# A change to a kernel

A Trainium2 kernel in Tile. Each change is traced through the code before it is run; then its result is given, and at the end why.

## The inputs

From the reference program:

~~~python
D_MODEL = 1024
BATCH = 1
SEQ = 1024
DEPTH = 2
N_MIXERS = 4
ROPE_THETA = 500000.0
Q_BLOCK = 128
LN_EPS = 1e-5
RMS_EPS = 1e-6
MAX_POS_OFFSET = 4096
DIFF_HEADS = 8
DIFF_HEAD_DIM = 64
FOX_HEADS = 16
FOX_HEAD_DIM = 64
MLA_HEADS = 16
MLA_NOPE = 64
MLA_ROPE = 32
MLA_V = 64
MLA_Q_RANK = 384
MLA_KV_RANK = 256
MOBA_HEADS = 16
MOBA_HEAD_DIM = 64
MOBA_BLOCK = 256
MOBA_TOPK = 3
MOBA_Q_CHUNK = 32
PARTIAL_ROT = 64 // 4
D_FF = 2816
CONV_WIDTH = 3
DEEPNORM_ALPHA = (2 * DEPTH) ** 0.25
DEEPNORM_BETA = (8 * DEPTH) ** -0.25
kernel_name = 'hybrid_interleaved_diff_fox_mla_moba_convffn'
~~~

The reference program's inputs, by name, type and shape:

~~~text
x: float32 [1, 1024, 1024]
positions: int32 [1, 1024]
diff_w_qkv: float32 [1, 1024, 3072]
diff_lambda_q1: float32 [1, 64]
diff_lambda_k1: float32 [1, 64]
diff_lambda_q2: float32 [1, 64]
diff_lambda_k2: float32 [1, 64]
diff_subln_g: float32 [1, 128]
diff_w_o: float32 [1, 1024, 1024]
fox_w_in: float32 [1, 1024, 3088]
fox_b_f: float32 [1, 16]
fox_w_o: float32 [1, 1024, 1024]
mla_w_down: float32 [0, 1024, 672]
mla_q_norm_g: float32 [0, 384]
mla_kv_norm_g: float32 [0, 256]
mla_w_uq: float32 [0, 384, 1536]
mla_w_ukv: float32 [0, 256, 2048]
mla_w_o: float32 [0, 1024, 1024]
moba_w_qkv: float32 [0, 1024, 3072]
moba_w_o: float32 [0, 1024, 1024]
ffn_w_in: float32 [2, 1024, 5632]
ffn_conv_w: float32 [2, 3, 2816]
ffn_conv_b: float32 [2, 2816]
ffn_w_out: float32 [2, 2816, 1024]
ln1_g: float32 [2, 1024]
ln1_b: float32 [2, 1024]
ln2_g: float32 [2, 1024]
ln2_b: float32 [2, 1024]
~~~

## The kernel

This version passes the check below. Parts that the changes do not touch are left out, as marked.

~~~python
import math
from contextlib import ExitStack
from itertools import chain
from functools import partial
import numpy as np
import concourse.bass as bass
from concourse import mybir
F32 = mybir.dt.float32
F32R = mybir.dt.float32r
BF16 = mybir.dt.bfloat16
I32 = mybir.dt.int32
AF = mybir.ActivationFunctionType
ALU = mybir.AluOpType
AX = mybir.AxisListType
PSUM = bass.MemoryType.PSUM
DRAM = bass.MemoryType.DRAM
P = 128
S = 1024
D = 1024
KT = D // P
NP = 8
FF = 2816
NF = FF // P
DH = 64
ALPHA = math.sqrt(2.0)
LN_EPS = 1e-5
RMS_EPS = 1e-6
LAM_INIT = 0.2
BIG = 3.0e38
ROPE_THETA = 500000.0
# ... lines 31 to 38 stand in the diff
LAG, VLAG, W_C = 1, 0, (6, 6)
FL = 1
TR = ((0, 1), (2, 3, 4), (5, 6, 7), ())
PIN = 1
PSF, PSN, PN17 = (0,), 3, 0
PN1, PN2, PN3 = 256, 0, 256
PF = (0, 0, 0, 0)
S2, S3 = 1, 1
# ... lines 47 to 53 stand in the diff
        self.tc, self.nc = tc, tc.nc
        self.i, self.out = ins, out
        pool = lambda **k: ctx.enter_context(tc.tile_pool(**k))
        self.cp = pool(name="const", bufs=1)
        self.xp = pool(name="act", bufs=16)
        self.wp = pool(name="wgt", bufs=3)
        self.qp = pool(name="qkv", bufs=7)
        self.tp = pool(name="tmp", bufs=4)
        self.pp = pool(name="prob", bufs=5)
        self.tt = pool(name="probT", bufs=3)
        self.lp = pool(name="bcast", bufs=2)
        self.sp = pool(name="small", bufs=8)
        self.ps = pool(name="psS", bufs=2, space=PSUM)
        self.pm = pool(name="psM", bufs=4, space=PSUM)
        self.dr = pool(name="scr", bufs=1, space=DRAM)
        self.nid, self.late = 0, None
    def nm(self, s):
        self.nid += 1
        return f"{s}_{self.nid}"
    def small(self, w=1, tag="sm", bufs=8):
        return self.sp.tile([P, w], F32, tag=f"{tag}{w}", name=self.nm(tag), bufs=bufs)
    def tmp(self, dt=F32, pool=None, tag="t", **k):
        return (pool or self.tp).tile([P, 1024], dt, tag=tag, name=self.nm(tag), **k)
    def split(self, hi, lo, src, scale=None, pin=False):
        nc = self.nc
        i = nc.scalar.activation(hi, src, AF.Copy, scale=1.0 if scale is None else scale)
        if pin:
            self.tc.keep_in_program_order(i)
        if scale is None:
            nc.vector.tensor_tensor(lo, src, hi.bitcast(F32), op=ALU.subtract)
        else:
            nc.vector.scalar_tensor_tensor(
                lo, src, scale, hi.bitcast(F32), op0=ALU.mult, op1=ALU.subtract)
    def mm3(self, out, wh, wl, xh, xl, start, stop, onto=False):
        mm = partial(self.nc.tensor.matmul, skip_group_check=onto)
        mm(out, wh, xh, start=start, stop=False)
        mm(out, wh, xl, start=False, stop=False)
        mm(out, wl, xh, start=False, stop=stop)
    def weight(self, src):
        return self.cut(self.fetch(src))
    def fetch(self, src):
        st = self.wp.tile([P, 1024], F32, tag="wst", name=self.nm("wst"), bufs=2)
        self.nc.sync.dma_start(st, src)
        return st
    def cut(self, st, alt=None, pin=False):
        if alt:
# ... lines 100 to 144 left out
    def lam_exp(self):
        nc, d = self.nc, self.lamd
        self.tc.keep_in_program_order(nc.scalar.activation(d, d, AF.Exp))
# ... lines 148 to 223 left out
    def split_q(self, l, par, src, scale, sl, lo, pin=False):
        a, b = par[0][:, sl], par[1][:, sl]
        self.split(a, lo, src, scale, pin)
# ... lines 227 to 242 left out
    def step(self):
        next(self.fill, None)
# ... lines 245 to 252 left out
    def ahead(self, i):
# ... lines 254 to 260 left out
        st = [self.wp.tile([P, 1024], F32, tag="wst", name=self.nm("wst"), bufs=2) for _ in range(2)]
        for s in range(2):
            self.w[s] = [self.wp.tile([P, 1024], F32R, tag=t, name=self.nm(t)) for t in ("wh", "wl")]
        for n in range(2):
            for s in range(2):
                ns = slice(n * 512, n * 512 + 512)
                nc.sync.dma_start(st[s][:, ns], self.slabs[s][:, ns])
                self.split(*[t[:, ns] for t in self.w[s]], st[s][:, ns])
                self.load_x(0, (4 * n + 2 * s,))
        self.rope_tables()
        for n in range(2):
            self.raw[4 + 2 * n, 1] = self.tmp(pool=self.wp, tag="wst", bufs=2)
        self.load_x(1)
    def first_pair_rotary(self, t):
        H, lo, hi = KT // 2, slice(0, 512), slice(512, 1024)
        dst = [self.tmp() for s in range(2)]
        self.xh, self.xl = {}, {}
        with self.tc.tile_critical(no_gpsimd_drain=True):
            self.nc.scalar.preload_act_table_set("trig_and_small")
        self.rope_angles()
        pt = lambda: self.tmp(pool=self.tt, tag="pt")
        self.raw = {(0, 0): pt(), (2, 0): self.tmp(pool=self.pp, tag="p"), (0, 1): pt(), (2, 1): pt()}
        self.first_loads()
        self.consts()
        self.rt = self.lp.tile([P, 1024], F32, tag="lg", name="rt")
        self.lam()
        pool = self.nc.gpsimd.dma_start
        sync = lambda *a: self.tc.keep_in_program_order(self.nc.sync.dma_start(*a))
        x, wv, B = self.i["xT"], self.i["wv0"], {}
        tiles = [self.qp.tile([P, 1024], F32, tag="q1", name=self.nm("vw")) for _ in range(7)] + [self.tmp()]
        pick = lambda kt, c: [self.raw[kt + n, c][:, ns] for n in (0, 2) for ns in (lo, hi)]
        s1, s2, s3 = pick(4, 1), pick(0, 0), pick(0, 1)
        c12 = [self.tmp(pool=self.pp, tag="p") for _ in range(4)]
        hold = t[5:7] + [self.tp.tile([P, 1024], F32R, tag="of", name=self.nm("vs"), bufs=1)]
        def weights(c):
            for r, ns in ((1, lo), (2, hi)):
                for k in range(H):
                    B[r, c, k] = tiles[4 * c - 4 + k][:, ns]
                    sync(B[r, c, k], wv[r * H - H + k][:, c * 512 - 512:c * 512])
        weights(1)
        weights(2)
        for n in (0, 2):
            a11, a21, a22 = self.raw[n, 0], self.raw[n, 1], self.raw[4 + n, 1]
            for d, y, z in ((a22, a21, a22), (a21, a21, a11), (a11, a11, a22)):
                self.nc.vector.tensor_tensor(d, y, z, op=ALU.add)
        steps = self.value_steps(0, B, (s1, s2, s3), lambda k: pool(s2[k], x[:, H + k, lo], accum_op=ALU.add),
                                 c12, hold)
        r = {"t": self.rt}
        for c in range(2):
# ... lines 310 to 315 stand in the diff
        for c in range(2):
            for j in range(2):
                self.after(V_ROT[c] - V_GA, self.gather, dst, r, c, j)
            self.after(V_ROT[c], self.turn, dst, r, c)
            for j in range(2):
                self.after(V_CUT[c], self.halves, dst, t, c, j)
        steps.run(4)
        steps.drains()
        steps.run(-4)
        self.ahead(2)
        steps.run(-2)
        self.load_values(0, 0, t)
        self.ahead(3)
        self.ready(2)
        steps.run(-1)
        self.ready(3)
        steps.run()
    def project_rotary(self, p, t):
        dst, r, i = [None] * 2, {"t": self.rt}, 2 * p
        for n, (s, c) in enumerate(((0, 0), (1, 0), (0, 1), (1, 1))):
            if n % 2:
                self.ahead(i + 2 + n // 2)
                self.after(5, self.ready, i + 2 + n // 2, True)
            if p == NP - 1 and n > 1:
                self.out_ahead(0, n - 2)
            ps = self.mbank()
            yield from self.dense_steps(ps, *self.w[i + s], c)
            if c == 0:
                dst[s] = self.tmp()
            self.after(D_EV, self.result, 0, p, s, c, ps, dst[s], t)
            self.after(D_EV + (5 if n == 0 else 1), self.gather, dst, r, c, s)
            if s == 1:
                self.after(D_ROT[c], self.turn, dst, r, c)
                for j in range(2):
                    self.after(D_CUT[c][j], self.halves, dst, t, c, j)
            if c:
                del self.w[i + s]
    def first_pair(self, l, t):
        H, lo, hi = KT // 2, slice(0, 512), slice(512, 1024)
        nc = self.nc
        sync, pool = nc.sync.dma_start, nc.gpsimd.dma_start
        for i in range(2):
            self.w[i] = self.weight(self.slabs[i])
        B, wv = {}, self.i["wv1"]
        def weights(c, tiles):
# ... lines 361 to 367 left out
        hold = t[5:7] + [self.tp.tile([P, 1024], F32R, tag="of", name=self.nm("vs"), bufs=1)]
# ... lines 369 to 371 left out
        steps = self.value_steps(l, B, (s1, s2, s3), lambda k: add(s2[k], H + k, 0), c12, hold)
        weights(1, [self.qp.tile([P, 1024], F32, tag="q0", name=self.nm("vw")) for _ in range(H)])
        for k in range(H):
            y = self.tmp(pool=self.wp, tag="wst", bufs=2) if k < 2 else self.tmp(pool=self.tt, tag="pt")
# ... lines 376 to 391 left out
        for n in range(H):
            steps.run(n + 1)
# ... lines 394 to 401 left out
        steps.drains()
        s2 += [y[:, ns] for y in (self.tmp(pool=self.tt, tag="pt"), self.tmp()) for ns in (lo, hi)]
# ... lines 404 to 406 left out
        steps.run(-4)
        self.ahead(2)
        steps.run(-2)
        self.load_values(l, 0, t)
        self.ahead(3)
        tb = self.forget_base()
        self.ready(2)
        steps.run(-1)
        self.forget_sums(t, tb)
        self.ready(3)
        steps.run()
    def value_steps(self, l, B, sums, fourth, c12, hold):
# ... lines 419 to 422 left out
        self.vv = [self.dr.tile([NP, P, KT, P], F32, name=f"vv{l}{f}") for f in range(2)]
# ... lines 424 to 429 left out
        def make(m, k):
            nonlocal n_s
            if m == 5:
                sub(B[1, 1, k], B[1, 1, k], B[1, 2, k])
            elif m == 6:
                neg(B[1, 1, k], B[1, 1, k], B[2, 2, k])
            elif m == 7:
                sub(B[1, 2, k], B[2, 2, k], B[1, 2, k])
            elif m == 4:
                neg(B[2, 1, k], B[1, 1, k], B[2, 1, k])
            w = B[{1: (1, 1), 2: (2, 1), 5: (1, 1), 6: (1, 1), 7: (1, 2), 3: (2, 2), 4: (2, 1)}[m] + (k,)]
            if m in plain:
                kt, c = plain[m]
                x = self.xh[kt + k, c], self.xl[kt + k, c]
            else:
                t = self.qtile(1 - l) if m == 3 and k in (1, 2) else hold[2 if m == 3 else n_s % len(hold)]
                n_s += 1
                x = t[:, lo], t[:, hi]
                self.split(*x, {5: s1, 7: s3, 6: s2, 3: s2}[m][k], pin=True)
                if m == 6:
                    fourth(k)
            self.flip = not self.flip
            bt = self.wp.tile([P, 1024], F32R, tag="wh" if self.flip else "wl", name=self.nm("wo"))
            self.split(bt[:, lo], bt[:, hi], w, pin=True)
            ops[m, k] = x, bt
        def product(m, ks):
            more = m in onto
            if ks[0] == 0:
                if more:
                    banks[m] = banks[onto[m]]
                elif m == 1:
# ... lines 461 to 464 left out
            for j in range(4):
                js = slice(j * P, j * P + P)
                for k in ks:
# ... lines 468 to 471 left out
                if ks[-1] == H - 1 and m != 1 and j:
                    drain(m, j - 1)
            for k in ks:
# ... lines 475 to 477 left out
        def parts(c, f, j, src, scale=None, t=None):
            if t is None:
                t = self.tt.tile([P, 1024], F32R, tag="pt", name=self.nm("vo"))
            u = t.rearrange("p (a b d) -> p a b d", a=n_h, b=2)
            self.split(u[:, :, 0], u[:, :, 1], one(src), scale)
            nc.sync.dma_start(self.vv[f][:, :, 4 * c + j].rearrange("a p d -> p a d"),
                              t.bitcast(F32).rearrange("p (a d) -> p a d", a=8))
        def drain(m, j):
# ... lines 486 to 488 left out
            elif m == 5:
                nc.scalar.copy(t[:, hi], b)
            elif m == 2:
# ... lines 492 to 496 left out
            elif m == 4:
                parts(1, 0, j, b, -1.0, self.qtile(1 - l) if j > 1 else None)
            elif m == 3:
# ... lines 500 to 505 left out
        return Steps([(1, (k,)) for k in range(H)] + [
            (m, ks) for ms in ((2,), (5, 6), (7,), (4,), (3,)) for ks in ((0,), (1,), (2, 3)) for m in ms],
            make, product, drain, len(hold))
# ... lines 509 to 511 left out
    def project(self, l, p, t):
        i = 2 * p
        for n, (s, c) in enumerate([(s, c) for s in range(2) for c in range(2)]):
            if n % 2:
                self.ahead(i + 2 + n // 2)
            else:
                self.after(W_CUT, self.ready, i + 1 + n // 2, True)
            if s and p == NP - 1:
# ... lines 520 to 522 left out
            self.after(D_EV, self.result, l, p, s, c, ps, None, t)
            if c:
                del self.w[i + s]
    def result(self, l, p, s, c, ps, dst, t, pin=False):
        sl = slice(c * 512, c * 512 + 512)
        if dst is not None:
            i = self.nc.scalar.activation(dst[:, sl], ps, AF.Copy, scale=-DH ** -0.5 if s == 0 else 1.0)
            if pin:
                self.tc.keep_in_program_order(i)
        elif s == 0:
# ... lines 533 to 560 left out
            for h in range(2):
                rows = 64 * j + 32 * h
                nc.sync.dma_start(x[48:80, c * 512 + h * 256:c * 512 + h * 256 + 256], r2[rows:rows + 32])
    def scores(self, l, q, kd, kl, h, qt):
        nc = self.nc
        r, rows = (0, slice(0, 66)) if l else (64 * h, slice(0, P))
        qz = self.qz[h][self.nz[h] % 2]
        self.nz[h] += 1
        nc.gpsimd.tensor_copy(qz[r:r + 64, :], q[r:r + 64, qt * P:qt * P + P])
        ln = (qt + 1) * P
        edge = 384 if ln == 640 else 512
        sb = self.sbank()[:, 512 - edge:]
        for ks in (slice(0, min(edge, ln)), slice(edge, ln)):
            if ks.start < ln:
                nc.tensor.matmul(sb[:, ks], q[:, qt * P:qt * P + P], kd[:, ks], start=True, stop=False)
                nc.tensor.matmul(sb[:, ks], qz[rows], kl[rows, ks], start=False, stop=True)
        mn = self.small(tag="nm")
        nc.vector.tensor_tensor_reduce(sb[:, :ln], sb[:, :ln], self.mask[:, S - ln:], 1.0, BIG,
                                       ALU.add, ALU.min, mn)
        return sb, ln, mn
    def diff_jobs(self, p, t):
        jobs = []
        for g, n in ((0, 4), (4, 4)) if p < NP - 2 else ((0, 4), (4, 2), (6, 2)) if p < NP - 1 else PAIRS:
            pts, a = [], []
            for qt in range(g, g + n):
                pr = {}
                jobs += [(qt, partial(self.diff_scores, t, qt, j, pr, pts, p == NP - 1, a if n - g == 4 else None))
                         for j in range(2)]
            jobs[-1] += (Values(self, 0, p, g, n, pts, t),)
        return jobs
    def packed(self, a, qt):
        if not a:
            a.append(self.tmp(pool=self.pp, tag="p"))
        w = qt * (qt + 1) // 2 * P
        return a[0][:, w:w + qt * P + P]
    def diff_scores(self, t, qt, j, pr, pts, last, a):
        nc = self.nc
        sb, ln, mn = self.scores(0, t[j], t[2 + j], t[4], j, qt)
        lsum = self.small(tag="ls")
        yield
        if a is not None:
            pt = self.tmp() if j else self.packed(a, qt) if qt < 3 else self.rt[:, 512:]
        elif j == 0:
            pt = self.tmp(pool=self.pp, tag="p")
        elif qt < 4 and not qt % 2:
# ... lines 606 to 612 stand in the diff
        if j == 0:
            nc.scalar.activation(pt[:, :ln], pt[:, :ln], AF.Copy, scale=rs)
            pr["p"] = pt
        else:
            p0 = pr["p"][:, :ln]
            nc.vector.tensor_tensor(rs, rs, self.nlam, op=ALU.mult)
            nc.vector.scalar_tensor_tensor(p0, pt[:, :ln], rs, p0, op0=ALU.mult, op1=ALU.add)
            pts.append(pr["p"])
        yield
    def of_tile(self):
        if self.of is None:
            self.of = self.otile()
        return self.of
    def diff_values(self, of, ob, g, n):
        nc, w = self.nc, n * P
        osl = of[:, g * P:g * P + w]
        nc.scalar.copy(osl, ob[:, :w])
        if n == 4:
            sr = self.tt.tile([P, 1024], F32R, tag="pt", name=self.nm("sq"))
            ms = ob
        else:
            sr = self.tp.tile([P, 512], F32R, tag="sq", name=self.nm("sq"), bufs=1)
            ms = ob[:, w:]
        hi, lo, done = sr[:, :w], sr[:, w:], []
        nc.scalar.activation(ms, osl, AF.Square)
        nc.scalar.copy(hi, ms)
        nc.vector.tensor_tensor(lo, ms, hi.bitcast(F32), op=ALU.subtract)
        for _ in range(FL):
            yield
        yield
        def sums():
            nc.tensor.matmul(ms, self.ones, hi, start=True, stop=False)
            nc.tensor.matmul(ms, self.ones, lo, start=False, stop=True)
            done.append(True)
        self.after(2, sums)
        yield
        while not done:
            yield
        if n == 4:
            sr = self.tmp(pool=self.tt, tag="pt")
            sq, rd = sr[:, :w], sr[:, w:]
        else:
            sq, rd = self.tp.tile([P, 256], F32, tag="sr", name=self.nm("sr"), bufs=1), ob[:, :w]
        nc.scalar.activation(rd, ms, AF.Ln, scale=1.0 / P, bias=self.eps_rms)
        nc.scalar.activation(rd, rd, AF.Exp, scale=-0.5)
# ... lines 658 to 663 left out
        return self.tp.tile([P, 1024], F32, tag="of", name=self.nm("of"), bufs=1)
# ... lines 665 to 681 left out
            self.mm3(ps[:16], self.wf[0][:, ws], self.wf[1][:, ws], self.xh[kt, c], self.xl[kt, c],
                     kt == 0, kt == KT - 1)
        nc.vector.tensor_scalar(self.z[:16, c * 512:c * 512 + 512], ps[:16], self.bf, None, op0=ALU.add)
    def gate_rows(self):
        nc = self.nc
        nc.sync.dma_start(self.zd, self.z[:16])
        w = self.tmp(pool=self.pp, tag="p")
        z, e, u, l, c = [w[:, j * P:j * P + P] for j in range(5)]
        self.chl = w[:, 5 * P:7 * P].bitcast(F32R)
        self.tri = w[:, 7 * P:]
        nc.sync.dma_start(self.tri, self.i["tri"])
        nc.sync.dma_start(z, self.zd.rearrange("h (b t) -> (h b) t", t=P))
        return z, e, u, l, c
    def forget_gates(self, z, e, u, l, c):
        nc = self.nc
        nc.vector.scalar_tensor_tensor(u, z, -1.0, z, op0=ALU.mult, op1=ALU.max)
        nc.scalar.activation(e, u, AF.Exp, scale=-1.0)
        nc.vector.tensor_scalar(u, e, 2.0, None, op0=ALU.add)
        nc.vector.reciprocal(u, u)
        nc.vector.tensor_tensor(e, e, u, op=ALU.mult)
        nc.vector.tensor_tensor(u, e, e, op=ALU.mult)
        nc.vector.tensor_scalar(l, u, 1.0 / 17, None, op0=ALU.mult)
        for k in (15, 13, 11, 9, 7, 5, 3, 1):
            nc.vector.scalar_tensor_tensor(l, l, 1.0 / k, u if k > 1 else e, op0=ALU.add, op1=ALU.mult)
        nc.vector.tensor_scalar(z, z, 0.0, None, op0=ALU.min)
        nc.vector.scalar_tensor_tensor(l, l, -2.0, z, op0=ALU.mult, op1=ALU.add)
        nc.vector.tensor_tensor_scan(c, self.ones.bitcast(F32), l, 0.0, op0=ALU.mult, op1=ALU.add)
        self.c = c
    def forget_base(self):
        nc, c = self.nc, self.c
        tb = self.sbank()
        nc.tensor.matmul(tb[:, 0:1], self.tri, c[:, P - 1:P], start=True, stop=True)
        nc.vector.tensor_scalar(c, c, tb[:, 0:1], None, op0=ALU.add)
        return tb[:, 512:]
    def forget_sums(self, t, tc):
        nc, c = self.nc, self.c
        hl = self.chl[:, :P], self.chl[:, P:]
        self.split(*hl, c)
        self.cd = self.dr.tile([2, 16, 1024], F32, name="cd")
        for j in range(2):
            nc.sync.dma_start(self.cd[j].rearrange("h (b t) -> (h b) t", t=P), hl[j].bitcast(F32))
        self.sum_rows(0, t, slice(0, 1024))
        nc.tensor.transpose(tc[:, :P], c, self.ident)
        self.cq = self.cp.tile([P, 16, 8], F32, name="cq")
        nc.vector.tensor_copy(self.cq.rearrange("p a b -> p (a b)"), tc[:, :P])
# ... lines 727 to 733 stand in the diff
            jobs[-1] += (Values(self, 1, p, g, n, pts, t, h),)
        return jobs
    def fox_scores(self, p, h, t, qt, pts, a):
        nc = self.nc
        cq = self.cq[:, 2 * p + h, qt:qt + 1]
        sb, ln, mn = self.scores(1, t[h], t[2 + h], t[4 + 3 * h], h, qt)
        lsum = self.small(tag="ls")
# ... lines 741 to 747 stand in the diff
        if h:
            nc.vector.tensor_scalar(pt[:, :ln], pt[:, :ln], rs, None, op0=ALU.mult)
        else:
            nc.scalar.activation(pt[:, :ln], pt[:, :ln], AF.Copy, scale=rs)
        pts.append(pt)
        yield
    def fox_values(self, of, ob, g, n, h):
        r, w = 64 * h, n * P
        osl = of[r:r + 64, g * P:g * P + w]
        self.nc.scalar.copy(osl, ob[64 - r:128 - r, :w])
        yield
        self.nc.vector.tensor_tensor(osl, ob[r:r + 64, :w], osl, op=ALU.add)
    def attention(self, l):
        nc = self.nc
        self.od = self.dr.tile([NP, P, 1024], F32, name=f"od{l}")
        tiles = lambda p: [self.qtile((p + l) % 2) for _ in range(7)] + \
            ([self.lp.tile([P, 1024], F32R, tag="lg", name=self.nm("kb"))] if l else [])
        self.wo = NP * 2
        self.slabs = [self.i[f"w{l}"][s * NP + p] for p in range(NP) for s in range(2)]
        self.slabs += [self.i[f"wo{l}"][k] for k in range(8)]
        self.w, self.stage, self.queue = {}, {}, []
        self.of = None
        if l == 1:
            self.gate_logits(0)
        cur = tiles(0)
        self.first_pair(l, cur) if l else self.first_pair_rotary(cur)
        live, values = [], []
        tl = [[] for _ in range(NP)]
        early = chain(*[self.project_rotary(p, tl[p]) for p in range(1, NP)])
        for p in range(NP):
            nxt = None
            if p < NP - 1:
                nxt = tiles(p + 1)
                if l == 0:
                    tl[p + 1] += nxt
                    self.fill, n = early, 32 + SHIFT * ((p == 0) - (p == NP - 2))
                else:
                    self.fill, n = self.project(l, p + 1, nxt), 32
                self.after(D_VAL, self.load_values, l, p + 1, nxt)
            else:
                self.fill, n = self.out_early(l), 64
            jobs = (self.diff_jobs if l == 0 else self.fox_jobs)(p, cur)
            done = 0
            if l == 1 and p == 0:
                for done in range(1, EARLY + 1):
                    self.step()
            total, acc, base = sum(j[0] + 1 + W_C[l] for j in jobs) - (W_V * 10 if l == 0 else 0), 0, done
            def steps(goal):
                nonlocal done
                while done < min(goal - 0.5, n):
                    self.step()
                    done += 1
            for job in jobs:
                live, values = self.tick(live, values, job)
                w = job[0] + 1 + W_C[l] - (W_V * self.coming(values) if l == 0 else 0)
                acc += w
                goal = base + (n - base) * acc / total
                steps(done + (goal - done) * FRAC)
                values = self.tock(values)
                steps(goal)
            while done < n:
                self.step()
                done += 1
            if l or p > NP - 3:
                next(self.fill, None)
            cur = nxt
        self.fill, n = self.out_late(l), 12
        while live or values:
            live, values = self.tick(live, values, None)
            values = self.tock(values)
            for _ in range(min(n, T_ST)):
                self.step()
                n -= 1
            if n == 0:
                self.pulse()
        for _ in range(n):
            self.step()
        self.load_o(7, self.of)
        for _ in self.fill:
            self.pulse()
    def tick(self, live, values, job):
        ready = []
        if job is not None:
            g = job[1]()
            next(g)
            live = live + [[g, 0, job[2] if len(job) > 2 else None]]
        for v in values:
            v.products()
        for v in values:
            v.evacuate()
        keep = []
        for e in live:
            e[1] += 1
            if e[1] == 1 + LAG:
                next(e[0])
            elif e[1] == 2 + LAG:
                next(e[0])
            if e[1] == 2 + LAG + VLAG:
                if e[2] is not None:
                    ready.append(e[2])
            else:
                keep.append(e)
        return keep, values + ready
    def coming(self, values):
# ... lines 852 to 858 stand in the diff
            v.finish()
        return [v for v in values if not v.over]
    def accumulate(self, acc, ps, alpha):
        if alpha is None:
            self.nc.vector.tensor_tensor(acc, ps, acc, op=ALU.add)
        else:
            self.nc.vector.scalar_tensor_tensor(acc, acc, alpha, ps, op0=ALU.mult, op1=ALU.add)
    def fetch_o(self, l, k):
        t = self.tmp()
        self.nc.sync.dma_start(t, self.od[k])
        self.og[k] = t
    def load_o(self, k, src=None, cs=(0, 1)):
        src = self.og[k] if src is None else src
        for c in cs:
            self.oh[k, c], self.ol[k, c] = self.xtile("xh"), self.xtile("xl")
            self.split(self.oh[k, c], self.ol[k, c], src[:, c * 512:c * 512 + 512])
    def o_lhs(self, k, tt):
        ts = slice(tt % 4 * P, tt % 4 * P + P)
        return self.oh[k, tt // 4][:, ts], self.ol[k, tt // 4][:, ts]
    def load_acc(self, tt):
        a = self.qp.tile([P, 1024], F32, tag=f"q{self.own}", name=self.nm("acc")) if tt < 7 else \
            self.tmp(pool=self.pp, tag="p")
        self.nc.sync.dma_start(a, self.resid[tt])
        self.acc.append(a)
    def accumulate(self, tt, n, ps, alpha, norm=None):
        a = self.acc[tt][:, n * 512:n * 512 + 512]
        self.nc.vector.scalar_tensor_tensor(
            a, a, alpha, ps, op0=ALU.mult, op1=ALU.add,
            **({} if norm is None else {"accum_out": norm.sums[:, tt, n:n + 1]}))
    def out_mm(self, ps, k, tt, n, first, last):
        wh, wl = self.w[self.wo + k]
        ns = slice(n * 512, n * 512 + 512)
        self.mm3(ps, *self.o_lhs(k, tt), wh[:, ns], wl[:, ns], k == first, k == last)
    def out_ahead(self, l, c):
        if c == 0:
            self.oh, self.ol, self.og = {}, {}, {}
            self.fetch_o(l, 0)
            self.after(8, self.load_o, 0, None, (0,))
        else:
            self.after(6, self.ready, self.wo + 1, True)
            self.after(3, self.load_o, 0, None, (1,))
            self.after(4, self.fetch_o, l, 1)
            self.after(8, self.load_o, 1)
    def out_early(self, l):
        self.ahead(self.wo + 2)
# ... lines 904 to 913 left out
        self.after(18, self.ahead, self.wo + 3)
        for g in range(2):
            if g == 1:
                self.ready(self.wo + 3)
                self.ahead(self.wo + 4)
                self.after(8, self.ready, self.wo + 4, True)
                self.after(20, self.ahead, self.wo + 5)
                self.after(21, self.ahead, self.wo + 6)
            ks, ts = (2 * g, 2 * g + 1), [(tt, n) for tt in range(8) for n in range(2)]
            end = 0 if g else 14
            for j, (tt, n) in enumerate(ts):
                if j == end:
                    two = [self.mbank() for _ in range(2)]
                    for k in ks:
                        for (t, m), ps in zip(ts[j:j + 2], two):
                            self.out_mm(ps, k, t, m, *ks)
# ... lines 930 to 932 left out
                elif j != end + 1:
                    ps = self.mbank()
                    for k in ks:
                        self.out_mm(ps, k, tt, n, *ks)
# ... lines 937 to 941 left out
    def out_late(self, l):
        norm = Norm(self, self.acc, "ln1", l)
        self.w[self.wo + 6] = self.cut(self.stage.pop(self.wo + 6), [self.qtile(1 - self.own) for _ in range(2)])
        self.ahead(self.wo + 7)
# ... lines 946 to 955 left out
        for k in range(4, 7):
# ... lines 957 to 959 left out
            if k == 4:
                self.w[self.wo + 7] = self.cut(self.stage.pop(self.wo + 7), [
                    self.tt.tile([P, 1024], F32R, tag="pt", name=self.nm("wa")) for _ in range(2)])
# ... lines 963 to 966 left out
        for tt in range(2, 8):
# ... lines 968 to 971 left out
            if tt == 6:
                self.after(4, ff.make, 2)
# ... lines 974 to 1039 left out
    def up_operand(self, g, u, m):
# ... lines 1041 to 1044 left out
        elif m == 6:
            tt(g[:, lo], u[:, lo], g[:, lo], op=ALU.subtract)
        elif m == 3:
            tt(u[:, lo], g[:, hi], g[:, lo], op=ALU.subtract)
        elif m == 7:
# ... lines 1050 to 1055 left out
    def up_steps(self, l, acc):
# ... lines 1057 to 1059 left out
        seq = [(0, 1), (1, 1), (0, 2), (1, 2), (2, 1), (2, 2)]
        seq += [(f, m) for m in (5, 6, 3, 7, 4) for f in (0, 1)]
        seq += [(2, 5), (2, 6), (2, 3), (2, 7), (3, 1), (2, 4)]
        seq += [(f, m) for f in range(3, NF) for m in (1, 5, 6, 3, 7, 2, 4) if (f, m) != (3, 1)]
        onto = {6: 1, 7: 1, 4: 1, 3: 5}
        def make(f, m):
            d = st.setdefault(f, {})
            if m == 1:
                d["wg"] = self.tmp(pool=self.tt, tag="pt") if f == 2 else \
                    self.wp.tile([P, 1024], F32, tag="wst", name=self.nm("wg"), bufs=2)
                nc.sync.dma_start(d["wg"], self.i["wi"][l, f])
            elif m == 5:
                d["wu"] = self.tmp()
                nc.sync.dma_start(d["wu"], self.i["wi"][l, NF + f])
            d[m, "w"] = self.up_operand(d["wg"], d.get("wu"), m)
        def product(f, m):
# ... lines 1076 to 1080 left out
            elif f < 3 and (m == 1 or (f, m) == (2, 2)):
# ... lines 1082 to 1092 left out
        def take(f, m):
# ... lines 1094 to 1099 left out
            elif m == 5:
                d["b"] = self.tmp(pool=self.tt, tag="pt")
# ... lines 1102 to 1106 left out
        def takes(f, m):
# ... lines 1108 to 1112 left out
            elif (f, m) == (2, 5):
# ... lines 1114 to 1116 left out
            elif f == 2 and m in (6, 3):
                self.gated(l, m == 3, st.pop(m == 3))
        return [([partial(make, *x)], partial(product, *x), partial(takes, *x)) for x in seq]
    def ffn(self, l):
        return Ffn(self, self.up_steps(l, self.acc), *self.down_steps(l))
    def gated(self, l, f, d):
# ... lines 1123 to 1126 left out
        nc.scalar.activation(t, g, AF.Identity, scale=cw[:, f, 2:3], bias=cb[:, f:f + 1])
# ... lines 1128 to 1139 left out
    def down_steps(self, l):
        nc = self.nc
        H = NF // 2
# ... lines 1143 to 1147 left out
        seq = [m for ms in passes for m in ms]
        first = {outs[m]: m for m in reversed(seq)}
        last = {outs[m]: m for m in seq}
        at = {}
# ... lines 1152 to 1168 left out
        def load_b(n, k):
            def tile(narrow):
                return self.wp.tile([P, 1024], F32, tag="wst", name=self.nm("wb"), bufs=2) if narrow else \
                    self.tmp(pool=self.tt, tag="pt")
# ... lines 1173 to 1184 left out
            elif n == 1:
# ... lines 1186 to 1217 left out
        def make(m, k):
            nonlocal n_a
            self.flip = not self.flip
            bt = self.wp.tile([P, 1024], F32R, tag="wh" if self.flip else "wl", name=self.nm("wo"))
            j = n_a % 6
            n_a += 1
            at = self.qtile(1 - self.own) if j == 0 else \
                self.tp.tile([P, 1024], F32R, tag="of", name=self.nm("oa"), bufs=1) if j == 1 else \
                self.pp.tile([P, 1024], F32R, tag="p", name=self.nm("oa"))
            ops[m, k] = at, bt
            for t, src in zip((at, bt), sides(m, k)):
                self.split(t[:, lo], t[:, hi], src)
        banks = {}
        def product(m, ks):
            more = m in onto
            if ks[0] == 0:
                if more:
                    banks[m] = banks[onto[m]]
                elif m == 1:
# ... lines 1237 to 1240 left out
            for j in range(4):
                js = slice(j * P, j * P + P)
                jl = slice(512 + j * P, 512 + j * P + P)
                for k in ks:
# ... lines 1245 to 1250 left out
                if ks[-1] == H - 1 and (j or m == 4):
                    drain(m, j if m == 4 else j - 1)
                if m == 4 and ks[-1] == H - 1 and l == 0:
                    self.transposes(acc, 0, TR[j])
            for k in ks:
                del ops[m, k]
        def drain(m, j):
            r, c = outs[m]
            t = acc[4 * r + j][:, c * 512:c * 512 + 512]
            nc.vector.scalar_tensor_tensor(
                t, t, ALPHA if first[r, c] == m else 1.0, banks[m][j], op0=ALU.mult, op1=ALU.add,
                **({"accum_out": self.norm2.sums[:, 4 * r + j, c:c + 1]} if last[r, c] == m else {}))
# ... lines 1263 to 1269 left out
            elif m == 2:
# ... lines 1271 to 1275 left out
        steps, start = [], 0
        for n, ms in enumerate(passes):
            g = G4 if n == 3 else G
            groups = [(k,) for k in range(H - g)] + [tuple(range(H - g, H))]
            for ks in groups:
                for m in ms:
                    steps.append(([partial(make, m, k) for k in ks], partial(product, m, ks),
                                  partial(drain, m, 3) if ks[-1] == H - 1 and m != 4 else None))
            for k in range(H):
                i = start + min(len(ms) * k, len(ms) * len(groups) - 1) - (LEAD if n < 3 else 8)
                when(i, load_b, n, k)
                if n < 2:
                    when(i, load_a, k, *((11, 21, 22), (12,))[n])
            start = len(steps)
        def load_acc(tt):
            t = self.qp.tile([P, 1024], F32, tag=f"q{self.own}", name=self.nm("acc")) if tt < 7 else \
                self.tmp(pool=self.pp, tag="p")
            nc.sync.dma_start(t, self.hs[tt])
            acc.append(t)
            self.acc = acc
        for tt in range(8):
            when(-4 if tt < 4 else 1 + tt, load_acc, tt)
        def norm():
            self.norm2 = Norm(self, acc, "ln2", l)
        when(6, norm)
        m6 = len(steps) - (H + 1 - G4)
        when(m6 + S2, lambda: self.norm2.root(st[0]))
        for tt in range(4):
            when(m6 + S2 + S3 + tt // 2, lambda tt=tt: self.norm2.apply(st[0], tt))
        if l == 0:
            self.xh, self.xl = {}, {}
        return steps, at
    def run(self):
        dram = lambda n, k: self.dr.tile([k, P, 1024], F32, name=n)
        self.hd, self.hs = dram("hd", 8), dram("hs", 8)
        self.ad = [self.dr.tile([P, 1024], F32, name=f"ad{f}") for f in range(NF)]
        self.t1, self.t2 = [[self.dr.tile([P, 512], F32, name=f"{n}_{k}") for k in range(NF // 2)]
                            for n in ("ta", "tb")]
        self.resid = self.i["x"].rearrange("(t p) d -> t p d", p=P)
        for l in range(2):
            self.own = (NP + l) % 2
            self.attention(l)
            self.ff.run()
            self.resid = self.hd
class Values:
    def __init__(self, k, l, p, g, n, pts, t, h=None):
        self.k, self.l, self.p, self.g, self.n, self.pts, self.h = k, l, p, g, n, pts, h
        self.v = t[5 + h:6 + h] if l else t[5:7]
        self.tb, self.hl, self.ob, self.end, self.over = [], [], None, None, False
        self.turns, w = [], 512
        for kt in range(g + n):
            q0 = max(0, kt - g)
            m = (n - q0) * P
            if w + m > 512:
                self.turns.append([])
# ... lines 1331 to 1336 stand in the diff
            self.turn_one(self.turns.pop(0))
            m += 1
        return m
    def turn_one(self, parts):
        k, nc = self.k, self.k.nc
        tb = k.mbank()
        w = 0
        for kt, col, q0, n in parts:
            for q in range(q0, self.n):
                nc.tensor.transpose(tb[:, w:w + P], self.pts[q][:, kt * P:kt * P + P], k.ident)
                w += P
        self.tb.append((tb, w, parts))
    def evacuate(self):
        k = self.k
        for tb, w, parts in self.tb:
            hl = k.tt.tile([P, 1024], F32R, tag="pt", name=k.nm("pt"))
            k.split(hl[:, :w], hl[:, 512:512 + w], tb[:, :w])
            self.hl.append((hl, parts))
        self.tb = []
    def products(self):
        k, mm = self.k, self.k.nc.tensor.matmul
        if self.hl and self.ob is None:
            self.ob = k.mbank()
        for hl, parts in self.hl:
            for kt, col, q0, n in parts:
                o, vs = self.ob[:, q0 * P:self.n * P], slice(kt * P, kt * P + P)
                h, l = hl[:, col:col + n], hl[:, 512 + col:512 + col + n]
                first, last = kt == 0, kt == self.g + self.n - 1
                if self.l == 0:
                    k.mm3(o, self.v[0][:, vs], self.v[1][:, vs], h, l, first, last)
                else:
                    mm(o, self.v[0][:, vs], h, start=first, stop=False)
                    mm(o, self.v[0][:, vs], l, start=False, stop=last)
                if last:
                    end = (k.of_tile(), self.ob, self.g, self.n)
                    self.end = k.diff_values(*end) if self.l == 0 else k.fox_values(*end, self.h)
        self.hl = []
    def finish(self):
        if self.end is not None and next(self.end, True):
            self.over = True
            if self.p < NP - 1 and self.h != 0:
                self.k.after(2, self.store)
    def store(self):
        qs = slice(self.g * P, (self.g + self.n) * P)
        self.k.nc.sync.dma_start(self.k.od[self.p][:, qs], self.k.of[:, qs])
class Steps:
    def __init__(self, seq, make, product, drain, ahead):
        self.seq, self.make, self.product, self.drain, self.ahead = seq, make, product, drain, ahead
        self.makes, self.first, self.last = [], [], None
        for m, ks in seq:
            self.first.append(len(self.makes))
            self.makes += [(m, k) for k in ks]
        self.made = self.done = 0
# ... lines 1390 to 1401 stand in the diff
            if self.last is not None:
                self.drain(self.last, 3)
            self.last = m if len(ks) > 1 and m != 1 else None
            if self.last in (6, 7) or self.done == len(self.seq):
                self.drain(self.last, 3)
                self.last = None
class Ffn:
    def __init__(self, k, up, down, at):
        self.k, self.steps, self.at, self.up = k, up + down, at, len(up)
        self.makes, self.first, self.made = [], [], 0
        for mk, _, _ in self.steps:
            self.first.append(len(self.makes))
            self.makes += mk
    def make(self, n):
        while self.made < min(len(self.makes), n):
            self.made += 1
            self.makes[self.made - 1]()
    def run(self):
        self.k.x_second()
        last = None
        for i, (_, run, after) in enumerate(self.steps):
            for fn in self.at.get(i - self.up, ()):
                fn()
            self.make(self.first[i] + (AHEAD if i else 2))
            if i > self.up:
                self.k.late, last = last, None
            run()
            if last is not None:
                last()
            last = after
        if last is not None:
            last()
class Norm:
    def __init__(self, k, acc, which, l):
        self.k, self.acc, self.which, self.l = k, acc, which, l
        nc = k.nc
        self.sums = k.sp.tile([P, 8, 2], F32, tag="sums", name=k.nm("sums"), bufs=2)
        self.g, self.b = [k.lp.tile([P, 1024], F32, tag="lg", name=k.nm("lg")) for _ in range(2)]
        nc.sync.dma_start(self.g, k.i[f"{which}_g"][l:l + 1].broadcast_to([P, 1024]))
        nc.sync.dma_start(self.b, k.i[f"{which}_b"][l:l + 1].broadcast_to([P, 1024]))
        if which == "ln1":
            k.after(8, self.halve)
        else:
            self.halve()
        self.final = which == "ln2" and l == 1
    def halve(self):
        self.k.tc.keep_in_program_order(
            self.k.nc.scalar.activation(self.g, self.g, AF.Copy, scale=-0.5))
# ... lines 1450 to 1453 left out
    def tiles(self, t0, n=1):
# ... lines 1455 to 1457 left out
    def stats(self, tt, st=None):
# ... lines 1459 to 1465 left out
        nc.scalar.activation(junk, self.acc[tt], AF.Square, bias=nm, accum_out=v)
        return st
    def root(self, st):
        nc, (_, _, v, y, t) = self.k.nc, st
        nc.scalar.activation(y, v, AF.Ln, scale=1.0 / D, bias=self.k.eps_ln)
        nc.scalar.activation(y, y, AF.Exp, scale=-0.5)
# ... lines 1472 to 1478 left out
    def apply(self, st, tt):
# ... lines 1480 to 1486 left out
        if n:
            nc.vector.tensor_tensor(t, nm, y, op=ALU.mult)
            nc.scalar.activation(a[:, h0], a[:, h0], AF.Identity, scale=y, bias=t)
            nc.gpsimd.tensor_tensor(a[:, h0], a[:, h0], self.g[:, h0], op=ALU.mult)
        u = k.tmp(pool=k.tt, tag="pt") if self.final and tt > 3 else a
# ... lines 1492 to 1502 left out
def _layout(inputs):
# ... lines 1504 to 1507 left out
    cols = (np.arange(NP)[:, None] * P + pair[None, :]).reshape(-1)
# ... lines 1509 to 1562 left out
~~~

## The check

Each version is built for the chip and then run in the instruction-level simulator with its race detector on. The run must end, and the outputs must be finite and agree with the reference within bounds. A version can fail by a data race, a semaphore race, a deadlock, NaN or inf, wrong values, a read of memory that it has not written, or a refusal by the build. The simulator fills memory that was never written with NaN and refuses most reads of bytes that still belong to an earlier tile. Tile gives a tile its slot at its first write; tiles of one tag take their slots in the order in which the code first writes them, while other ready work may be reordered; a deadlock over slots is found when the kernel is built. The race detector takes semaphore waits and drains, with what follows from them, as order. Queue order serves between TensorE's matmuls and transposes, except in the row-tile case below; on another engine it does not order a compute instruction's write after an earlier compute instruction's read, whatever the distance. It also counts as data races, when nothing orders them, two engines on one PSUM bank and 32-partition quadrant, reads included; two matmuls from different row tiles of one tiling mode into one bank and quadrant; and two Pool instructions in which different Q7 cores both read or both write the same 16 partitions, the cores being counted from each operand's start partition. A wait on an engine's compute instruction covers its earlier compute instructions. Most reads of SBUF or PSUM bytes last written under another tensor's name are refused, padding included.

## Change 1, to the kernel above

~~~diff
--- before.py
+++ after.py
@@ -31,8 +31,8 @@
 PAIRS = [(g, 2) for g in range(0, 8, 2)]
 AHEAD = 6
 EARLY = 2
-D_EV, D_ROT, D_CUT = 1, (7, 7), ((11, 11), (11, 11))
-V_ROT, V_GA, V_CUT = (20, 42), 19, (31, 54)
+D_EV, D_ROT, D_CUT = 1, (7, 5), ((11, 11), (8, 8))
+V_ROT, V_GA, V_CUT = (20, 42), 19, (31, 72)
 SHIFT = 4
 W_CUT = 3
 D_VAL = 10
@@ -47,7 +47,7 @@
 M7, G4 = 15, 5
 T_ST, N_R, N_A = 2, 4, 6
 X0_A, X0_B, X1 = 1, 2.5, 14
-W_V, FRAC = 1, 0
+W_V, FRAC = 0, 0
 POOL_SUMS = (1, 2, 5, 6, 7)
 class Trunk:
     def __init__(self, ctx, tc, ins, out):
@@ -310,6 +310,8 @@
             ps = [self.mbank() for _ in range(2)]
             for _ in zip(*[self.dense_steps(ps[s], *self.w[s], c) for s in range(2)]):
                 pass
+            if c:
+                steps.prepare(2)
             for s in range(2):
                 self.result(0, 0, s, c, ps[s], dst[s], t, True)
         self.lam_exp()
@@ -606,7 +608,7 @@
             pt = self.rt[:, 512:]
         else:
             pt = self.tmp() if last and qt > 2 else self.tmp(pool=self.wp, tag="wst", bufs=2)
-        nc.scalar.activation(pt[:, :ln], sb[:, :ln], AF.Exp, bias=mn, scale=-1.0, accum_out=lsum)
+        _i = nc.scalar.activation(pt[:, :ln], sb[:, :ln], AF.Exp, bias=mn, scale=-1.0, accum_out=lsum); print("EXP", getattr(_i, "name", getattr(getattr(_i, "ins", _i), "name", _i)), locals().get("p"), locals().get("h"), qt, getattr(pt,"name",None))
         yield
         rs = self.small(tag="rs")
         nc.vector.reciprocal(rs, lsum)
@@ -727,7 +729,7 @@
     def fox_jobs(self, p, t):
         jobs = []
         for h, g, n in [(h, g, 4) for h in range(2) for g in (0, 4)] if p < NP - 1 else \
-                [(h, g, n) for g, n in PAIRS for h in range(2)]:
+                [(h, g, n) for g, n in ((0, 4), (4, 2), (6, 2)) for h in range(2)]:
             pts, a = [], []
             jobs += [(qt, partial(self.fox_scores, p, h, t, qt, pts, a if n - g == 4 and qt < 3 else None))
                      for qt in range(g, g + n)]
@@ -741,7 +743,7 @@
         nc.vector.scalar_tensor_tensor(mn, mn, cq, cq, op0=ALU.subtract, op1=ALU.add)
         yield
         pt = self.packed(a, qt) if a is not None else self.tmp() if qt % 4 == 3 else self.tmp(pool=self.pp, tag="p")
-        nc.scalar.activation(pt[:, :ln], sb[:, :ln], AF.Exp, bias=mn, scale=-1.0, accum_out=lsum)
+        _i = nc.scalar.activation(pt[:, :ln], sb[:, :ln], AF.Exp, bias=mn, scale=-1.0, accum_out=lsum); print("EXP", getattr(_i, "name", getattr(getattr(_i, "ins", _i), "name", _i)), locals().get("p"), locals().get("h"), qt, getattr(pt,"name",None))
         yield
         rs = self.small(tag="rs")
         nc.vector.reciprocal(rs, lsum)
@@ -852,7 +854,7 @@
         n = sum(len(v.turns) for v in values)
         return min(n, 1 if values and values[0].l == 0 else 2)
     def tock(self, values):
-        n = 1 if values and values[0].l == 0 else 2
+        n = values[0].rate() if values else 0
         for v in values:
             n -= v.turn(n)
         for v in values:
@@ -1331,6 +1333,8 @@
                 w = 0
             self.turns[-1].append((kt, w, q0, m))
             w += m
+    def rate(self):
+        return 1 if self.l == 0 or self.n == 4 and len(self.turns) < 5 and self.p < NP - 2 else 2
     def turn(self, n):
         m = 0
         while m < n and self.turns:
@@ -1390,12 +1394,25 @@
     def drains(self):
         for j in range(4):
             self.drain(1, j)
+    def prepare(self, n):
+        while self.made < n:
+            self.make(*self.makes[self.made])
+            self.made += 1
+    def free(self, n, i):
+        m, k = self.makes[n]
+        old = [self.makes[n - 6]]
+        if m in (5, 6, 7):
+            summed = [e for e in self.makes[:n] if e[0] in (5, 6, 7)]
+            old += summed[-3:-2]
+        elif m == 3:
+            old += [(7, 3), (3, 0)] if k == 3 else [(7, 3)] if k == 0 else []
+        return all(any(e[0] == j and e[1] in ks for j, ks in self.seq[:i]) for e in old)
     def run(self, n=0):
         while self.done < (n if n > 0 else len(self.seq) + n):
             i = self.done
-            while self.made < min(len(self.makes), self.first[i] + self.ahead):
-                self.make(*self.makes[self.made])
-                self.made += 1
+            self.prepare(min(len(self.makes), self.first[i] + self.ahead))
+            while i > 3 and self.made < len(self.makes) and self.free(self.made, i):
+                self.prepare(self.made + 1)
             m, ks = self.seq[i]
             self.product(m, ks)
             self.done += 1
~~~

### Trace

1. The hunks in order.
- D_ROT[1] goes 7 to 5, D_CUT[1] 11 to 8, V_CUT[1] 54 to 72: when `turn` and `halves` are emitted for column half 1.
- W_V goes 1 to 0: layer 0 step pacing.
- `steps.prepare(2)` stands before the c=1 results: tags "wh"/"wl".
- Two `print` lines.
- Fox jobs of the last pair: groups (0,4),(4,2),(6,2) per head; tags "p" and "t", mbank tiles.
- `tock` takes its count from `values[0].rate()`; the new `rate` gives 1 or 2: mbank tiles and the life of the probability tiles.
- `Steps.prepare`, `free` and a longer `run` loop: wh/wl, `hold`, q tiles.

2. Delays. In `project_rotary`, with n=3, gather comes after D_EV+1=2 pulses, turn after 5, halves after 8, so the order stays gather, turn, halves. The c=1 gather of s=0 is registered 8 steps after the c=0 turn: about 16+7=23 against 24+2=26. It stays behind. V_CUT[1]=72 serves columns 512 and up, first read by qt=4. Value steps make 28 operands with 4 column blocks each; whether each block pulses is in lines left out. Eight jobs with rotary steps also precede qt=4. No fault is shown.

3. W_V=0 only removes subtracted weights, and `while done < n` still completes the fill. The prints use `locals().get`, so an absent `p` gives None. Harmless.

4. `prepare(2)`. The makes are (1,0) and (1,1). wh and wl have bufs=3; w[0] and w[1] use two of each, and the two makes take one wh and one wl. Their sources B[1,1,0] and B[1,1,1] were loaded by `weights(1)` earlier, with pinned sync DMAs. The pinned splits need nothing from the c=1 results that follow. Closed by the third slot of each tag.

5. `free`. The sequence has 22 entries and 28 makes. At i=4 the ordinary prepare reaches 7. Then n=7 needs (1,1): done. n=8, (5,0), needs (1,2): done. n=9, (6,0), needs (1,3): done. n=10 needs (2,0): not in seq[:4], stop. Is `hold` overwritten too soon? For summed index j, `summed[-3:-2]` is index j-3, the same hold entry modulo 3, and its product must be done. By the last trip, i=18: n=25 needs (7,3): done; n=26 needs (4,0): done; n=27 needs (3,0): stop. At i=19 the ordinary count is also 27, so `ready(2)` sees the same makes as before. The (3,1),(3,2) q tiles plus two drains of m=4 take 4 slots, and in layer 0 B tiles 0-3 are dead after make 23. Holds.

6. Fox last pair. With exps at job+1 and values ready at job+2, the most "p" tiles alive is 4 (qt4, qt5 of both heads), and one more is allowed for acc 7. qt3 and qt7 use "t". At p=7 the rate is 2, so turns keep up by themselves.

7. `rate` for p<6 in layer 1. Turns of (0,4): kt0 512, kt1 384, kt2+kt3 384, so 3. Turns of (4,4): kt0..kt4 512 each, kt5 384, kt6+kt7 384, so 7. Each head yields 10 turns per 8 jobs, and `tock` runs once per job. The old count of 2 gave 16 per 8. Is the new count at least 10 per 8?

8. By hand, with t=0 the tock where the first Values (A) is ready; B, C, D at 4, 8, 12. A turns at 0,1,2, evacuates at 3, has products at 4, is over at 5. While A is at the head, `len(self.turns) < 5` gives rate 1, so B gets one at 4 and one at 5 (7 to 5). At 6 B is head with 5: rate 2, 3 left; then 7, 8, 9 one each. B stays until 12; C takes 10, 11, 12. D takes 13, 14, 15 while C lingers, down to 4 when D becomes head: rate 1, through 19. Every later (4,4) likewise falls to 4 during its predecessor's three linger tocks. So the steady rate is 1 per tock: 10 tocks per 8 jobs.

9. Last turns of each pair, against the ready time of its last group: p0 ready 12, ends 19; p1 28, 39; p2 44, 59; p3 60, 79; p4 76, 99; p5 92, 119. Nothing catches up before p=6. Emission of the turns slips by 4 tocks per pair.

10. Does late emission matter? The q tags have 7 slots; nxt of p+1 shares its tag with pair p-1. Five of pair p-1's tiles are free after its scores, but the two value tiles wait for the products of both heads (`self.v = t[5 + h:6 + h]`). So the sixth and seventh first writes of nxt wait for p-1's last products of head 0 and of head 1 in turn. At p=5 the jobs start about tick 75, and the s=1 results come about ticks 87 and 91. The last products of p4 are emitted at about 101.

11. Banks. psM has bufs=4, and dense steps, `tb` and `ob` all use `mbank`. The banks of s=1,c=0 and s=1,c=1 of project(6) cannot be evacuated before p4's last products of head 0. About tick 95 project(7) fills a third. Its result needs q tiles of p5, thus p5's scores, whose score banks wait for exps, whose five "p" slots wait for p5 transposes emitted after 100. The open `ob` is the fourth. The next `tb` of p4 (turns run to 99) has no slot, though p4's products need its transposes. First writes within a tag follow code order, so this `tb` cannot overtake. The result waits for products, the products for `tb`, and `tb` for the results' banks: a cycle.

12. Correction on certainty: `result` and the mbank helper for fox are partly left out, so exact write order of nxt tiles is not seen. Any order still leaves two of seven writes waiting. Reordering of other ready work does not free the banks.

13. Weighing. No unordered access appears, since Tile derives the waits. Makes ahead are closed by `free`. The growing lag of turns behind jobs is certain from the printed lines; the cycle over mbank, q and "p" slots follows from it with some unseen lines between. The forecast is a deadlock over slots found at the build, in layer 1 around p=4 or p=5.

Verdict before the run: it deadlocks (chance of passing: 36 in 100).

### Result

The version deadlocked.

~~~text
DeadlockException: Deadlock detected!
Tile wst_2734_14710 (needed by I-14711, InstDMACopy from kernel.py::96) is waiting for a slot of tag 'wst' of pool 'wgt' (bufs=2); all of that tag's slots are held by wst_2605_14174, wst_2673_14446.
Tile p_2626_14268 (needed by I-14269, InstActivation from kernel.py::746) is waiting for a slot of tag 'p' of pool 'prob' (bufs=5); all of that tag's slots are held by p_2558_13970, p_2565_14000, p_2581_14067, p_2612_14206, p_2619_14237.
Tile s_2636_14292 (needed by I-14293, InstMatmult from kernel.py::577) is waiting for a slot of tag 's' of pool 'psS' (bufs=2); all of that tag's slots are held by s_2614_14220, s_2621_14251.
If the tiles on a line above must be live at the same time, raise bufs= for their tag or give some of them another tag.
  line 1575, in kernel: with tile.TileContext(nc) as tc:
~~~

## Trying a fix

Steps 8 to 11 hold the fault: turns fall behind. `p_2626` finds five slots held by `p_2558` to `p_2619`, `s_2636` both psS slots by `s_2614` and `s_2621`, and `wst_2734` likely waits behind them. A repair must take the rate from the first group that still has turns.

~~~diff
--- before.py
+++ after.py
@@ -855,5 +855,5 @@
         return min(n, 1 if values and values[0].l == 0 else 2)
     def tock(self, values):
-        n = values[0].rate() if values else 0
+        n = next((v.rate() for v in values if v.turns), 0)
         for v in values:
             n -= v.turn(n)
~~~

A finished group no longer sets the rate. A (4,4) group then turns 2, 2, 1, 1, 1 and a (0,4) group 1, 1, 1: eight tocks per eight jobs, so the lag stays at one tock. The "p" tiles peak at five when the next group's first exp precedes that last turn: three, one and one, exactly the slots. That tight count, and the new grouping of the last pair with its partly unseen output steps, are the risks; passing is more likely. Chance of passing: 77 in 100.

The patched version passed the check.

The run confirms the patch for the check; it was not run on a chip. It cures the lag and keeps the change's parts, giving up only rate 1 on a (4,4) group's early turns. "must take the rate from the first group" is too strong: a fixed 2 or a count over all waiting groups would also keep up. "likely waits behind them" rests on left-out lines. "three, one and one, exactly the slots" is a miscount. The first two of a (4,4) group's three "p" tiles have had their last transposes, of key tiles 4 and 5, before its last turn. So in code order three are alive at the next group's exp, and the steady peak is four, for example three of one group and the packed tile of the next. The two prints remain and could go.

## Why change 1 failed

Work whose draining is emitted more slowly than new work arrives, for long enough, outgrows a fixed number of slots. The rule here comes from `tock`, which asked `values[0].rate()`: a group with no turns left stays at the head until it is over, and its `len(self.turns) < 5` holds. Before the change the constant 2 for layer 1 gave room for sixteen turns in eight jobs.

On a chip. The build stops while the instructions are being ordered, so no program exists and nothing reaches a chip.

The trace in hindsight. Steps 7 to 9 decided the case: ten turns in ten tocks against eight jobs, and the ends 19, 39 and 59 recount correctly. The closing chain in step 11 is not what the message shows: "The next `tb` of p4 (turns run to 99) has no slot" names psM, while no psM or q tag waits there. The simpler count was missed: with code order kept, tick 17 already asks for six "p" tiles against `bufs=5`: three of the first pair's last group, one packed and two new. The message shows the full "p" slots but not what held back the transposes that would have freed them, so that last link stays unshown. The "p=4 or p=5" of step 13 rests on step 11 and on left-out lines; the message does not name the pair. The patched version keeps `prepare`, `free`, the delays, the last-pair groups and the prints, so for this check none of them fails beside the mended count.

To carry over. When a pacing rule is read from the head of a queue, check what it returns while the head is finished but not yet removed, then count the tiles alive at each tick against `bufs`.
